# A change to a kernel

A Trainium2 kernel in Tile for eight cores. Each change is traced through the code before it is run; then its result is given, and at the end why.

## The inputs

From the reference program:

~~~python
D_MODEL = 2048
BATCH = 1
SEQ = 512
DEPTH = 1
BRANCH_W = D_MODEL // 2
HEAD_DIM = 128
N_HEADS_A = BRANCH_W // HEAD_DIM
DH_A = HEAD_DIM // 2
DV_A = HEAD_DIM
N_HEADS_B = BRANCH_W // HEAD_DIM
N_KV_B = N_HEADS_B // 4
GROUP_B = N_HEADS_B // N_KV_B
DH_B = HEAD_DIM
ROPE_THETA = 10000.0
GRID_W = 64
Q_BLOCK = 128
EPS = 1e-6
COL_SIZES = (
    N_HEADS_A * 2 * DH_A,
    N_HEADS_A * 2 * DH_A,
    N_HEADS_A * DV_A,
    BRANCH_W,
    N_HEADS_B * DH_B,
    N_KV_B * DH_B,
    N_KV_B * DH_B,
    BRANCH_W,
    D_MODEL,
    D_MODEL,
)
COL_TOTAL = int(sum(COL_SIZES))
SPLIT_POINTS = tuple(int(c) for c in np.cumsum(COL_SIZES)[:-1])
kernel_name = "hybrid_gated_diffattn_axialgqa_block"
_drawn_inputs = setup_float32
def setup_float32(seed: int = 0) -> dict:
    key = jax.random.key(0)
    ks = jax.random.split(key, 16)
    f32 = jnp.float32
    x = jax.random.normal(ks[0], (BATCH, SEQ, D_MODEL), f32)
    norm_g = 1.0 + 0.01 * jax.random.normal(ks[1], (DEPTH, D_MODEL), f32)
    w_in = jax.random.normal(ks[2], (DEPTH, D_MODEL, COL_TOTAL), f32) * D_MODEL ** -0.5
    lambda_q1 = 0.1 * jax.random.normal(ks[3], (DEPTH, DH_A), f32)
    lambda_k1 = 0.1 * jax.random.normal(ks[4], (DEPTH, DH_A), f32)
    lambda_q2 = 0.1 * jax.random.normal(ks[5], (DEPTH, DH_A), f32)
    lambda_k2 = 0.1 * jax.random.normal(ks[6], (DEPTH, DH_A), f32)
    subln_g = 1.0 + 0.01 * jax.random.normal(ks[7], (DEPTH, DV_A), f32)
    q_norm_g = 1.0 + 0.01 * jax.random.normal(ks[8], (DEPTH, DH_B), f32)
    k_norm_g = 1.0 + 0.01 * jax.random.normal(ks[9], (DEPTH, DH_B), f32)
    w_out_a = jax.random.normal(ks[10], (DEPTH, BRANCH_W, D_MODEL), f32) * BRANCH_W ** -0.5
    w_out_b = jax.random.normal(ks[11], (DEPTH, BRANCH_W, D_MODEL), f32) * BRANCH_W ** -0.5
    w_o = jax.random.normal(ks[12], (DEPTH, D_MODEL, D_MODEL), f32) * D_MODEL ** -0.5
    final_g = 1.0 + 0.01 * jax.random.normal(ks[13], (D_MODEL,), f32)
    return {"x": x, "norm_g": norm_g, "w_in": w_in,
            "lambda_q1": lambda_q1, "lambda_k1": lambda_k1,
            "lambda_q2": lambda_q2, "lambda_k2": lambda_k2,
            "subln_g": subln_g, "q_norm_g": q_norm_g, "k_norm_g": k_norm_g,
            "w_out_a": w_out_a, "w_out_b": w_out_b, "w_o": w_o, "final_g": final_g}
def setup_float32(seed=0):
    import zlib
    import numpy as np
    out = dict(_drawn_inputs(seed))
    spreads = {}
    factors = {'norm_g': 8.0,
     'lambda_q1': 8.0,
     'lambda_k1': 5.961,
     'lambda_q2': 8.0,
     'lambda_k2': 2.728,
     'subln_g': 8.0,
     'q_norm_g': 8.0,
     'k_norm_g': 8.0,
     'final_g': 5.551}
    for name, (base, spread) in spreads.items():
        noise = np.random.default_rng([zlib.crc32(name.encode()), seed]).standard_normal(out[name].shape)
        drawn = base * np.exp(spread * noise) if base else spread * noise
        out[name] = __import__('jax').numpy.asarray(drawn.astype(out[name].dtype))
    for name, factor in factors.items():
        out[name] = (out[name] * factor).astype(out[name].dtype)
    return out
def setup_inputs():
    return {k: jnp.asarray(v).astype(jnp.bfloat16) for k, v in setup_float32(0).items()}
~~~

## The kernel

This version passes the check below.

~~~python
import numpy as np
from concourse import mybir
import concourse.bass as bass
from concourse.libnrt import (
    PhysicalAddress,
    get_dma_mask_from_physical,
    logical_to_physical_core_id,
)
from concourse.masks import make_identity
BF = mybir.dt.bfloat16
F16 = mybir.dt.float16
F32 = mybir.dt.float32
I32 = mybir.dt.int32
AF = mybir.ActivationFunctionType
OP = mybir.AluOpType
AX = mybir.AxisListType
EPS = 1e-6
GROUPS = [list(range(8))]
def input_shard_spec():
    return {}
def _tables():
    inv = 1.0 / (10000.0 ** (np.arange(0, 64, 2, dtype=np.float32) / np.float32(64)))
    s = np.arange(512, dtype=np.float32)
    angs = [s[:, None] * inv, np.floor(s / 64)[:, None] * inv, (s % 64)[:, None] * inv]
    cos = np.concatenate([np.concatenate([np.cos(a), np.cos(a)], 1) for a in angs], 1)
    sin = np.concatenate([np.concatenate([-np.sin(a), np.sin(a)], 1) for a in angs], 1)
    both = np.stack([cos, sin], 1).reshape(4, 128, 2, 192).transpose(1, 2, 0, 3)
    return np.ascontiguousarray(both.reshape(128, 2 * 4 * 192)).astype(np.float16)
def _kv_tables():
    full = _tables().reshape(128, 2, 4, 192)
    out = np.zeros((8, 128, 514), np.float16)
    for r in range(8):
        if r < 4:
            half = full[:, :, :, 64 + 64 * (r % 2):128 + 64 * (r % 2)]
            out[r, :, 512] = 1
        else:
            half = np.zeros((128, 2, 4, 64), np.float16)
            half[:, 0] = 1
            out[r, :, 513] = 1
        out[r, :, :512] = half.reshape(128, 512)
    return out
def kernel(tc, ins, outs):
    nc = tc.nc
    x, w = ins["x"], ins["w_in"]
    tab = nc.inline_tensor(_tables(), name="ropetab")
    kvtab = nc.inline_tensor(_kv_tables(), name="kvtab")
    out = outs[0]
    pid_sp = nc.sync.partition_id()
    o128 = nc.sync.snap(pid_sp * 128)
    o64 = nc.sync.snap(pid_sp * 64)
    o256 = nc.sync.snap(pid_sp * 256)
    ohalf = nc.sync.snap((pid_sp % 2) * 64)
    g2p = nc.gpsimd.snap((nc.gpsimd.partition_id() // 4) * 2)
    with (
        tc.sbuf_pool(name="sb", bufs=1) as sb,
        tc.psum_pool(name="ps", bufs=1) as ps,
        tc.manual_schedule(
            engines={
                mybir.EngineType.PE, mybir.EngineType.DVE, mybir.EngineType.Activation,
                mybir.EngineType.Pool,
            }
        ),
    ):
        def t(shape, dt, name, bufs=None, tag=None):
            kw = {}
            if bufs:
                kw = dict(bufs=bufs, tag=tag or name)
            return sb.tile(shape, dt, name=name, **kw)
        def acc(name, tag="f"):
            return ps.tile([128, 512], F32, name=name, tag=tag, bufs=2)
        def po(name, shape=(128, 512)):
            return ps.tile(list(shape), F32, name=name, tag="o", bufs=2)
        turn = [0]
        def bank(name):
            turn[0] += 1
            return ps.tile([128, 512], F32, name=name, tag=("tp", "kv")[turn[0] % 2], bufs=1)
        def rsqrt_steps(dst, src, n, scale, tagp):
            v = t([128, n], F32, tagp + "_v")
            h = t([128, n], F32, tagp + "_h")
            y = t([128, n], F32, tagp + "_y")
            q = t([128, n], F32, tagp + "_q")
            nc.vector.tensor_scalar(v[:], src, scale, EPS, op0=OP.mult, op1=OP.add)
            yield
            nc.vector.tensor_scalar(
                y[:].bitcast(I32), v[:].bitcast(I32), 1, None, op0=OP.logical_shift_right
            )
            nc.vector.tensor_scalar(h[:], v[:], -0.5, None, op0=OP.mult)
            yield
            nc.vector.tensor_scalar(
                y[:].bitcast(I32), y[:].bitcast(I32), -1.0, float(0x5F3759DF),
                op0=OP.mult, op1=OP.add,
            )
            for it in range(2):
                yield
                nc.vector.tensor_tensor(q[:], y[:], y[:], op=OP.mult)
                yield
                nc.vector.tensor_tensor(q[:], q[:], h[:], op=OP.mult)
                yield
                nc.vector.scalar_tensor_tensor(
                    dst if it == 1 else y[:], q[:], 1.5, y[:], op0=OP.add, op1=OP.mult
                )
        def rsqrt(*args):
            for _ in rsqrt_steps(*args):
                pass
        xt = t([128, 4, 2048], BF, "xt", bufs=1, tag="xm")
        gn16 = t([16, 128], BF, "gn16")
        w1 = t([128, 16, 4, 128], BF, "w1", bufs=1, tag="w1")
        wkv = t([128, 16, 64], BF, "wkv")
        wz = t([128, 16, 2, 128], BF, "wz", bufs=1, tag="wz")
        wg = t([128, 16, 2, 256], BF, "wg", bufs=1, tag="wg")
        rt = t([128, 2, 4, 192], F16, "rt", bufs=1, tag="rt")
        lam4 = t([128, 4, 64], BF, "lam4")
        gq = t([128, 128], BF, "gq")
        gk = t([128, 64], BF, "gk")
        kt = t([128, 514], F16, "kt")
        gs = t([128, 128], BF, "gs")
        gf = t([128, 256], BF, "gf")
        xr = x[0].rearrange("(s p) d -> p s d", p=128)
        wr = w[0].rearrange("(k p) c -> p k c", p=128)
        def load_x(c):
            nc.sync.dma_start(
                out=xt[:, :, c * 256:(c + 1) * 256], in_=xr[:, :, c * 256:(c + 1) * 256]
            )
        def load_gate(j, base, kk, n):
            ks = slice(n * kk, n * kk + n)
            nc.sync.dma_start(out=wg[:, ks, j, :], in_=wr[:, ks, bass.ds(o256 + base, 256)])
        def load_w1(k, n):
            ks = slice(k, k + n)
            for j, base in enumerate((4096, 0, 1024, 2048)):
                nc.sync.dma_start(
                    out=w1[:, ks, j, :], in_=wr[:, ks, bass.ds(o128 + base, 128)]
                )
        load_x(0)
        nc.scalar.dma_start(out=gn16[:], in_=ins["norm_g"][0].rearrange("(k p) -> k p", p=128))
        load_x(1)
        for c in range(8):
            ks = slice(2 * c, 2 * c + 4)
            if c % 2 == 0:
                load_gate(0, 6656, c // 2, 4)
            load_w1(2 * c, 2)
            if c % 2 == 0:
                nc.sync.dma_start(out=wkv[:, ks, :], in_=wr[:, ks, bass.ds(o64 + 5120, 64)])
            if c < 6:
                load_x(c + 2)
            if c == 5:
                nc.sync.dma_start(out=kt[:], in_=kvtab[bass.ds(pid_sp, 1), :, :].rearrange("r p c -> (r p) c"))
                nc.sync.dma_start(
                    out=gk[:], in_=ins["k_norm_g"][0, bass.ds(ohalf, 64)].partition_broadcast(128)
                )
        def load_small():
            nc.scalar.dma_start(out=rt[:], in_=tab[:, :].rearrange("p (a s c) -> p a s c", a=2, s=4))
            for tl, n in ((gq, "q_norm_g"), (gs, "subln_g")):
                nc.scalar.dma_start(out=tl[:], in_=ins[n][0].partition_broadcast(128))
            for j, n in enumerate(("lambda_q1", "lambda_k1", "lambda_q2", "lambda_k2")):
                nc.scalar.dma_start(out=lam4[:, j, :], in_=ins[n][0].partition_broadcast(128))
        for kk in range(2):
            for j, base in enumerate((3072, 5632)):
                ks = slice(8 * kk, 8 * kk + 8)
                nc.sync.dma_start(
                    out=wz[:, ks, j, :], in_=wr[:, ks, bass.ds(o128 + base, 128)]
                )
        idb = t([128, 128], BF, "idb")
        idh = t([128, 128], F16, "idh")
        onesh = t([128, 128], F16, "onesh")
        epst = t([128, 1], F32, "epst")
        nc.vector.memset(epst[:], EPS)
        warm = t([128, 512], BF, "warm", bufs=1, tag="junk")
        nc.vector.memset(warm[:], 0.0)
        wp = bank("wp")
        for i in range(8):
            nc.tensor.matmul(wp[:], warm[:, 0:128], warm[:], start=True, stop=True)
        make_identity(nc, idb[:])
        fallt = t([128, 4, 8, 129], F32, "fallt")
        nc.gpsimd.memset(fallt[:], 0.0)
        nc.vector.tensor_copy(idh[:], idb[:])
        nc.vector.memset(onesh[:], 1.0)
        xpb = [
            b[:].bitcast(BF).rearrange("p (h s c) -> p h s c", h=2, s=4)[:, 0]
            for b in (bank("xpb0"), po("xpb1"))
        ]
        nc.tensor.transpose(xpb[1][:, 0, 0:16], gn16[:], idb[0:16, 0:16])
        gT = t([128, 16], F32, "gT")
        nc.vector.tensor_copy(gT[:], xpb[1][:, 0, 0:16])
        xT = t([128, 16, 512], F16, "xT")
        qkv = [acc(f"qkv{s}", "sf"[s % 2]) for s in range(4)]
        kvp = bank("kvp")
        gpa = po("gpa")
        junk = t([128, 512], BF, "junk", bufs=1, tag="junk")
        ss = t([128, 4, 4], F32, "ss")
        def xpose(k):
            for s in range(4):
                nc.tensor.transpose(xpb[k % 2][:, s, :], xt[:, s, k * 128:(k + 1) * 128], idb[:])
            src = xpb[k % 2].rearrange("p a b -> p (a b)")
            nc.vector.tensor_scalar(xT[:, k, :], src, gT[:, k:k + 1], None, op0=OP.mult)
        def squares(h):
            for s in range(4):
                nc.scalar.activation(
                    junk[:], xt[:, s, h * 512:(h + 1) * 512], AF.Square, accum_out=ss[:, s, h:h + 1]
                )
        def proj_gate(k):
            nc.tensor.matmul(
                gpa[:], wg[:, k, 0, 0:128], xT[:, k, :], start=(k == 0), stop=(k == 15)
            )
        def proj_kv(k, s):
            nc.tensor.matmul(
                kvp[:, s * 64:(s + 1) * 64], xT[:, k, s * 128:(s + 1) * 128], wkv[:, k, :],
                start=(k == 0 and s == 0), stop=(k == 15), skip_group_check=True,
            )
        def proj(k, s):
            nc.tensor.matmul(
                qkv[s][:], xT[:, k, s * 128:(s + 1) * 128], w1[:, k].rearrange("p a b -> p (a b)"),
                start=(k == 0), stop=(k == 15),
            )
        TAIL = 12
        for h in range(4):
            squares(h)
            if h == 1:
                load_small()
        for k in range(4):
            xpose(k)
        done = 4
        for k in range(TAIL):
            proj_gate(k)
            for s in range(4):
                proj(k, s)
                if s == 1 and k == 10:
                    xpose(done)
                    done += 1
            for s in range(4):
                proj_kv(k, s)
            if done < 16:
                xpose(done)
                done += 1
        assert done == 16
        sst = t([128, 4], F32, "sst")
        nc.vector.reduce_sum(sst[:], ss[:], axis=AX.X)
        rstd = t([128, 4], F32, "rstd")
        rsqrt(rstd[:], sst[:], 4, 1.0 / 2048, "rx")
        hrstd = t([128, 4], F32, "hrstd")
        dgr = t([128, 4, 128], F16, "dgr")
        nlam = t([128, 1], F32, "nlam")
        def rest_of_stats():
            nc.vector.tensor_scalar(hrstd[:], rstd[:], 0.5, None, op0=OP.mult)
            for s in range(4):
                nc.vector.tensor_scalar(dgr[:, s, :], idh[:], rstd[:, s:s + 1], None, op0=OP.mult)
            lprod = t([128, 2, 64], F32, "lprod")
            nc.vector.tensor_tensor(lprod[:], lam4[:, 0::2, :], lam4[:, 1::2, :], op=OP.mult)
            lsum = t([128, 2], F32, "lsum")
            nc.vector.reduce_sum(lsum[:], lprod[:], axis=AX.X)
            lexp = t([128, 2], F32, "lexp")
            nc.scalar.activation(lexp[:], lsum[:], AF.Exp)
            nc.vector.scalar_tensor_tensor(
                nlam[:], lexp[:, 1:2], -0.2, lexp[:, 0:1], op0=OP.add, op1=OP.subtract
            )
        tabf = t([128, 2, 4, 384], F16, "tabf")
        tabk = t([128, 2, 4, 64], F16, "tabk")
        def swapped(ap):
            return ap.rearrange("p (b h f) -> p b h f", h=2, f=32)[:, :, ::-1, :]
        def blocks(ap):
            return ap.rearrange("p (b h f) -> p b h f", h=2, f=32)
        gsw = t([128, 128], BF, "gsw")
        flags = t([128, 2], F32, "flags")
        ge = t([128, 64], F32, "ge")
        gesw = t([128, 64], F32, "gesw")
        nc.gpsimd.tensor_copy(flags[:], kt[:, 512:514])
        nc.gpsimd.tensor_scalar(
            ge[:], gk[:], flags[:, 0:1], flags[:, 1:2], op0=OP.mult, op1=OP.add
        )
        nc.gpsimd.tensor_copy(blocks(gesw[:]), swapped(ge[:]))
        for a, gg in ((0, ge), (1, gesw)):
            nc.gpsimd.tensor_tensor(
                tabk[:, a], kt[:, 256 * a:256 * a + 256].rearrange("p (s c) -> p s c", s=4),
                gg[:].unsqueeze(1).to_broadcast([128, 4, 64]), op=OP.mult,
            )
        nc.gpsimd.tensor_copy(blocks(gsw[:]), swapped(gq[:]))
        for a, gg in ((0, gq), (1, gsw)):
            nc.gpsimd.tensor_copy(
                tabf[:, a, :, 128:384].rearrange("p s (b c) -> p s b c", b=4),
                rt[:, a, :, 0:64].unsqueeze(2).to_broadcast([128, 4, 4, 64]),
            )
            nc.gpsimd.tensor_tensor(
                tabf[:, a, :, 0:128], rt[:, a, :, 64:192],
                gg[:].unsqueeze(1).to_broadcast([128, 4, 128]), op=OP.mult,
            )
        wts = t([128, 32, 256], BF, "wts", bufs=1, tag="w1")
        woa, wob, wo = wts[:, 0:8], wts[:, 8:16], wts[:, 16:32]
        def load_out(dst, n, k, m):
            nc.sync.dma_start(
                out=dst[:, k:k + m],
                in_=ins[n][0].rearrange("(k p) c -> p k c", p=128)[:, k:k + m, bass.ds(o256, 256)],
            )
        xres = t([128, 4, 256], BF, "xres")
        kvm = t([128, 256], F16, "kvm")
        kvx = t([128, 264], F16, "kvx")
        kvall = t([128, 8, 264], F16, "kvall")
        oallA = t([128, 8, 512], BF, "oallA")
        oallB = t([128, 8, 512], BF, "oallB")
        mallt = t([128, 2, 8, 512], BF, "mallt", bufs=1, tag="xm")
        mall = [mallt[:, h] for h in range(2)]
        def send(cc, j, dst, src):
            inc = cc.remote_dma_broadcast_einops(
                dst, src, remote_sem=cc.sems[j], repeat="R p f -> S p R f"
            )
            cc.wait_inc(cc.sems[j], inc, acquire=[dst])
        X = t([128, 4, 512], F16, "X")
        R = t([128, 4, 384], F16, "R")
        qTA = t([128, 512], F16, "qTA")
        kTA = t([128, 512], F16, "kTA")
        kqTB = t([128, 2, 512], F16, "kqTB")
        kTB, qTB = kqTB[:, 0], kqTB[:, 1]
        ssqk = t([128, 8], F32, "ssqk")
        ssp = t([128, 4], F32, "ssp")
        rqk = t([128, 8], F32, "rqk")
        scq = t([128, 4], F32, "scq")
        ZA = t([128, 4, 128], BF, "ZA")
        ZB = t([128, 4, 128], BF, "ZB")
        thg = t([128, 2, 2, 512], BF, "thg")
        rbc = t([128, 512], F16, "rbc")
        Rq = t([128, 4, 128], F16, "Rq")
        def rope(s):
            nc.scalar.activation(X[:, s, :], qkv[s][:], AF.Copy, scale=rstd[:, s:s + 1])
            t1 = t([128, 384], F16, "t1", bufs=2)
            t2 = t([128, 384], F16, "t2", bufs=2)
            nc.vector.tensor_tensor(t1[:], X[:, s, 0:384], tabf[:, 0, s, :], op=OP.mult)
            nc.vector.tensor_tensor(
                blocks(t2[:]), swapped(X[:, s, 0:384]), blocks(tabf[:, 1, s, :]), op=OP.mult
            )
            nc.vector.tensor_tensor(R[:, s, :], t1[:], t2[:], op=OP.add)
            jq = t([128, 128], F16, "jq", bufs=2)
            nc.scalar.activation(jq[:], X[:, s, 0:128], AF.Square, accum_out=ssqk[:, s:s + 1])
        def halves(b, dt=F16):
            return b[:].bitcast(dt).rearrange("p (h s c) -> p h s c", h=2, s=4)
        def rope_T(s):
            for j in range(2):
                nc.tensor.transpose(rT[j][:, s, :], R[:, s, (j + 1) * 128:(j + 2) * 128], idh[:])
        def flat(ap):
            return ap.rearrange("p a b -> p (a b)")
        later = []
        def z_post(s, zp):
            th_z = t([128, 256], F32, "th_z", bufs=2)
            zs = t([128, 256], F32, "zs", bufs=2)
            za = t([128, 128], F32, "za", bufs=2)
            def one():
                nc.scalar.activation(th_z[:], zp[:, 0:256], AF.Tanh, scale=hrstd[:, s:s + 1])
            def two():
                nc.vector.scalar_tensor_tensor(
                    zs[:], th_z[:], 1.0, zp[:, 0:256], op0=OP.add, op1=OP.mult
                )
                nc.gpsimd.tensor_scalar(ZB[:, s, :], zs[:, 128:256], hrstd[:, s:s + 1], None, op0=OP.mult)
                nc.gpsimd.tensor_scalar(za[:], zs[:, 0:128], hrstd[:, s:s + 1], 0.8, op0=OP.mult, op1=OP.mult)
                nc.gpsimd.tensor_tensor(ZA[:, s, :], za[:], gs[:], op=OP.mult)
            later.append([one, two])
        def gate_act(b, c, src):
            gt = t([128, 512], F32, "gt", bufs=2)
            def one():
                nc.vector.tensor_tensor(gt[:], src, rbc[:], op=OP.mult)
            def two():
                nc.scalar.activation(thg[:, b, c, :], gt[:], AF.Tanh, scale=0.5)
            later.append([one, two])
        def run_later(n=1):
            for _ in range(n):
                for steps in list(later):
                    steps.pop(0)()
                    if not steps:
                        later.remove(steps)
        def filler():
            for s in range(4):
                zp = acc(f"zp{s}")
                for k in range(16):
                    nc.tensor.matmul(
                        zp[:, 0:256], xT[:, k, s * 128:(s + 1) * 128],
                        wz[:, k].rearrange("p a b -> p (a b)"), start=(k == 0), stop=(k == 15),
                    )
                    if k == 15:
                        z_post(s, zp)
                    yield 1
            for b, c in ((0, 1), (1, 0), (1, 1)):
                gp = acc(f"gp{b}{c}")
                for k in range(16):
                    nc.tensor.matmul(
                        gp[:], wg[:, k, b, c * 128:(c + 1) * 128], xT[:, k, :],
                        start=(k == 0), stop=(k == 15),
                    )
                    if k == 15:
                        gate_act(b, c, gp[:])
                    yield 2
        fillit = filler()
        filled = [0]
        def fill(n):
            while n > 0:
                step = next(fillit, None)
                if step is None:
                    return
                n -= step
                filled[0] += step
        denA = t([128, 4, 2], F32, "denA")
        denB = t([128, 4], F32, "denB")
        vB = t([128, 4, 128], F16, "vB")
        kn = t([128, 4, 128], F16, "kn")
        def a_score(q, h):
            sp = acc(f"sA{q}{h}", "s")
            nc.tensor.matmul(
                sp[:], qTA[64 * h:64 * h + 64, q * 128:(q + 1) * 128],
                kTA[64 * h:64 * h + 64, :], start=True, stop=True,
            )
            return sp
        def row_max(sp):
            nb = t([128, 1], F32, "nb", bufs=4)
            nc.vector.reduce_max(nb[:], sp[:], axis=AX.X, negate=True)
            return nb
        def expo(sp, nb, h, den):
            P = t([128, 512], BF, f"P{h}", bufs=2)
            nc.scalar.activation(P[:], sp[:], AF.Exp, bias=nb[:], accum_out=den)
            return P
        def a_T(q, P1, P2, dg):
            pt = bank(f"ptA{q}")
            for kb in range(4):
                ks = slice(kb * 128, (kb + 1) * 128)
                nc.tensor.matmul(pt[:, ks], P1[:, ks], dg[:, 0], start=True, stop=False)
                nc.tensor.matmul(pt[:, ks], P2[:, ks], dg[:, 1], start=False, stop=True)
            return pt
        def pv(o, q, PT, V):
            for kb in range(4):
                nc.tensor.matmul(
                    o[:, q * 128:(q + 1) * 128], PT[:, kb * 128:(kb + 1) * 128], V(kb),
                    start=(kb == 0), stop=(kb == 3),
                )
        def kv_own():
            nc.vector.tensor_tensor(
                kvm[:].rearrange("p (s c) -> p s c", s=4),
                kvp[:, 0:256].rearrange("p (s c) -> p s c", s=4),
                rstd[:].unsqueeze(2).to_broadcast([128, 4, 64]), op=OP.mult,
            )
            for s in range(4):
                jk = t([128, 64], F16, "jk", bufs=2)
                nc.scalar.activation(
                    jk[:], kvm[:, s * 64:(s + 1) * 64], AF.Square, accum_out=ssp[:, s:s + 1]
                )
            k1 = t([128, 256], F16, "k1")
            k2 = t([128, 256], F16, "k2")
            nc.vector.tensor_tensor(k1[:], kvm[:], flat(tabk[:, 0]), op=OP.mult)
            nc.vector.tensor_tensor(blocks(k2[:]), swapped(kvm[:]), blocks(flat(tabk[:, 1])), op=OP.mult)
            nc.vector.tensor_tensor(kvx[:, 0:256], k1[:], k2[:], op=OP.add)
            hi = kvx[:, 256:260].bitcast(BF)
            nc.vector.tensor_copy(hi, ssp[:])
            nc.vector.tensor_tensor(kvx[:, 260:264].bitcast(BF), ssp[:], hi, op=OP.subtract)
        def b_kv_steps():
            nc.gpsimd.tensor_copy(
                vB[:].rearrange("p s (i c) -> p i s c", i=2),
                kvall[:, bass.ds(g2p + 4, 2), 0:256].rearrange("p i (s c) -> p i s c", s=4),
            )
            kst = t([128, 2, 8], BF, "kst")
            nc.gpsimd.tensor_copy(kst[:], kvall[:, bass.ds(g2p, 2), 256:264].bitcast(BF))
            nc.vector.reduce_sum(
                ssqk[:, 4:8], kst[:].rearrange("p i (h s) -> p s (i h)", h=2), axis=AX.X
            )
            yield
            yield from rsqrt_steps(rqk[:], ssqk[:], 8, 1.0 / 128, "rqk")
            yield
            nc.vector.tensor_scalar(scq[:], rqk[:, 0:4], 128.0 ** -0.5, None, op0=OP.mult)
            nc.gpsimd.tensor_tensor(
                kn[:].rearrange("p s (i c) -> p i s c", i=2),
                kvall[:, bass.ds(g2p, 2), 0:256].rearrange("p i (s c) -> p i s c", s=4),
                rqk[:, 4:8].unsqueeze(1).unsqueeze(3).to_broadcast([128, 2, 4, 64]), op=OP.mult,
            )
            nc.gpsimd.tensor_tensor(
                Rq[:], R[:, :, 0:128], scq[:].unsqueeze(2).to_broadcast([128, 4, 128]), op=OP.mult
            )
        def b_qkT():
            pk = halves(bank("pk"))
            for j, src in enumerate((kn, Rq)):
                for s in range(4):
                    nc.tensor.transpose(pk[:, j, s, :], src[:, s, :], idh[:])
            nc.vector.tensor_copy(
                kqTB[:].rearrange("p a b -> p (a b)"), pk.rearrange("p j s c -> p (j s c)")
            )
        def b_score(q):
            sp = acc(f"sB{q}", "s")
            nc.tensor.matmul(sp[:], qTB[:, q * 128:(q + 1) * 128], kTB, start=True, stop=True)
            return sp
        def b_T(q, PB):
            pt = halves(bank(f"ptB{q}"), BF)[:, 0]
            for kb in range(4):
                nc.tensor.transpose(pt[:, kb, :], PB[:, kb * 128:(kb + 1) * 128], idb[:])
            PT = t([128, 512], BF, "PT", bufs=2)
            nc.vector.tensor_copy(PT[:], flat(pt))
            return PT
        ro = t([128, 4], F32, "ro")
        so = t([128, 4], F32, "so")
        def subln_steps():
            ri = t([128, 4], F32, "ri")
            sn = t([128, 4], F32, "sn")
            nc.vector.tensor_tensor(ri[:], denA[:, :, 0], denA[:, :, 1], op=OP.mult)
            yield
            nc.vector.reciprocal(ri[:], ri[:])
            yield
            nc.vector.tensor_tensor(sn[:], ri[:], ri[:], op=OP.mult)
            yield
            nc.vector.tensor_tensor(sn[:], sn[:], so[:], op=OP.mult)
            yield
            yield from rsqrt_steps(ro[:], sn[:], 4, 1.0 / 128, "ro")
            yield
            nc.vector.tensor_tensor(ro[:], ro[:], ri[:], op=OP.mult)
        def o_square(oA, q):
            jo = t([128, 128], BF, "jo", bufs=2)
            nc.scalar.activation(jo[:], oA[:, q * 128:(q + 1) * 128], AF.Square, accum_out=so[:, q:q + 1])
        def gate_o(og, q, o, sc, Z):
            nc.vector.scalar_tensor_tensor(
                og[:, q, :], o[:, q * 128:(q + 1) * 128], sc[:, q:q + 1], Z[:, q, :],
                op0=OP.mult, op1=OP.mult,
            )
        def gate_T(p, og, q):
            nc.tensor.transpose(p[:, q, :], og[:, q, :], idb[:])
        def step(it, n):
            for _ in range(n):
                next(it, None)
        def load_late():
            load_out(woa, "w_out_a", 0, 2)
            for kk in range(4):
                load_gate(1, 8704, kk, 4)
            load_out(woa, "w_out_a", 2, 6)
            load_out(wob, "w_out_b", 0, 8)
            load_out(wo, "w_o", 0, 8)
            load_out(wo, "w_o", 8, 8)
            nc.sync.dma_start(out=xres[:], in_=xr[:, :, bass.ds(o256, 256)])
            nc.sync.dma_start(
                out=gf[:], in_=ins["final_g"][bass.ds(o256, 256)].partition_broadcast(128)
            )
        with tc.collective(
            replica_groups=GROUPS,
            shared_outs=[kvall[:], oallA[:], oallB[:], mallt[:], fallt[:]], sems=9,
        ) as cc:
            for k in range(TAIL, 16):
                for s in range(4):
                    proj_kv(k, s)
            kv_own()
            send(cc, 0, kvall[:], kvx[:])
            rest_of_stats()
            rbp = bank("rbp")
            for s in range(4):
                for k in range(TAIL, 16):
                    proj(k, s)
                if s == 3:
                    load_late()
                if s == 0:
                    for k in range(TAIL, 16):
                        proj_gate(k)
                    for i in range(4):
                        nc.tensor.matmul(
                            rbp[:, i * 128:(i + 1) * 128], onesh[:], dgr[:, i, :], start=True, stop=True
                        )
                    nc.scalar.copy(rbc[:], rbp[:])
                    rT = [halves(po("rTq"))[:, 0], halves(bank("rTk"))[:, 0]]
                rope(s)
                if s == 3:
                    rope_T(0)
            fill(3)
            rope_T(1)
            fill(5)
            rope_T(2)
            fill(5)
            rope_T(3)
            nc.scalar.copy(kTA[:], flat(rT[1]))
            nc.vector.tensor_scalar(qTA[:], flat(rT[0]), 0.125, None, op0=OP.mult)
            fill(5)
            sA = [a_score(0, 0), a_score(0, 1)]
            bkv = b_kv_steps()
            step(bkv, 3)
            oA = po("oA")
            oB = po("oB")
            vA = lambda kb: X[:, kb, 384:512]
            vBf = lambda kb: vB[:, kb, :]
            nb = [row_max(sA[0])]
            step(bkv, 1)
            nb.append(row_max(sA[1]))
            step(bkv, 2)
            gate_act(0, 0, gpa[:])
            P = [expo(sA[h], nb[h], h, denA[:, 0, h:h + 1]) for h in range(2)]
            run_later()
            fill(8)
            PTs = [None] * 4
            FA, FA2, FB = 4, 2, 4
            for q in range(4):
                nxt = [a_score(q + 1, 0)] if q < 3 else [b_score(0)]
                fill(FA)
                dg = t([128, 2, 128], BF, "dg", bufs=2)
                nc.vector.tensor_scalar(
                    dg[:, 1], idb[:], denA[:, q, 0:1], nlam[:], op0=OP.mult, op1=OP.mult
                )
                nbn = [row_max(nxt[0])]
                nc.vector.tensor_scalar(dg[:, 0], idb[:], denA[:, q, 1:2], None, op0=OP.mult)
                step(bkv, 2)
                nxt.append(a_score(q + 1, 1) if q < 3 else b_score(1))
                fill(FA2)
                if q > 0:
                    pv(oA, q - 1, PTs[q - 1], vA)
                pt = a_T(q, P[0], P[1], dg)
                nbn.append(row_max(nxt[1]))
                if q < 3:
                    P = [expo(nxt[h], nbn[h], h, denA[:, q + 1, h:h + 1]) for h in range(2)]
                else:
                    P = [expo(nxt[h], nbn[h], 0, denB[:, h:h + 1]) for h in range(2)]
                PTs[q] = t([128, 512], BF, "PT", bufs=2)
                nc.scalar.copy(PTs[q][:], pt[:])
                step(bkv, 4)
                if q == 2:
                    b_qkT()
                run_later()
            ogA = t([128, 4, 128], BF, "ogA")
            ogB = t([128, 4, 128], BF, "ogB")
            rdB = t([128, 4], F32, "rdB")
            sub = subln_steps()
            PTb = [None] * 4
            for q in range(4):
                PTb[q] = b_T(q, P[0])
                P = P[1:]
                if q == 0:
                    fill(2)
                    pv(oA, 3, PTs[3], vA)
                else:
                    pv(oB, q - 1, PTb[q - 1], vBf)
                    fill(2)
                if q < 2:
                    sp = b_score(q + 2)
                    nbq = row_max(sp)
                    P.append(expo(sp, nbq, 0, denB[:, q + 2:q + 3]))
                if q == 1:
                    for i in range(4):
                        o_square(oA, i)
                if q >= 1:
                    step(sub, 5)
                run_later()
                fill(FB)
            pv(oB, 3, PTb[3], vBf)
            fill(64 - filled[0])
            step(sub, 100)
            run_later(2)
            pA = halves(bank("oTA"), BF)[:, 0]
            pB = halves(bank("oTB"), BF)[:, 0]
            oTA = t([128, 512], BF, "oTsA")
            oTB = t([128, 512], BF, "oTsB")
            for q in range(4):
                gate_o(ogA, q, oA, ro, ZA)
            nc.vector.reciprocal(rdB[:], denB[:])
            fill(8)
            for q in range(4):
                gate_T(pA, ogA, q)
            nc.scalar.copy(oTA[:], flat(pA))
            send(cc, 1, oallA[:], oTA[:])
            for q in range(4):
                gate_o(ogB, q, oB, rdB, ZB)
            fill(8)
            for q in range(4):
                gate_T(pB, ogB, q)
            nc.scalar.copy(oTB[:], flat(pB))
            send(cc, 2, oallB[:], oTB[:])
            fill(16)
            run_later(2)
            fill(32)
            run_later(2)
            fill(1000)
            run_later(2)
            sqd = t([128, 1], F32, "sqd")
            nc.scalar.activation(sqd[:], epst[:], AF.Sqrt)
            for h in range(2):
                hs = slice(h * 256, (h + 1) * 256)
                ys = []
                for b, (wt, oall) in enumerate(((woa, oallA), (wob, oallB))):
                    y = acc(f"y{h}{b}", "fs"[b])
                    for c in range(2):
                        for k in range(8):
                            nc.tensor.matmul(
                                y[:, c * 256:(c + 1) * 256], wt[:, k, c * 128:(c + 1) * 128],
                                oall[:, k, hs], start=(k == 0), stop=(k == 7),
                            )
                    m = t([128, 2, 256], BF, f"m{b}", bufs=2)
                    nc.vector.scalar_tensor_tensor(
                        m[:], thg[:, b, :, hs], 1.0, y[:].rearrange("p (c s) -> p c s", c=2),
                        op0=OP.add, op1=OP.mult,
                    )
                    ys.append(m)
                mT = t([128, 512], BF, "mT", bufs=2)
                nc.vector.tensor_tensor(
                    mT[:], ys[0][:].rearrange("p c s -> p (c s)"), ys[1][:].rearrange("p c s -> p (c s)"), op=OP.add
                )
                send(cc, 3 + h, mall[h], mT[:])
            ots = t([128, 4, 8, 256], BF, "ots", bufs=1, tag="wg")
            def send_to_first(s, fin):
                for arm in tc.SwitchCoreId([mybir.EngineType.Pool], n=512):
                    rank = arm.logical % 8
                    phys = [
                        logical_to_physical_core_id(
                            arm.logical - rank + r, arm.node_id_4, trn_type="TRN2"
                        )
                        for r in range(8)
                    ]
                    masks = [get_dma_mask_from_physical(p, phys[0]) for p in phys[1:]]
                    to = PhysicalAddress.from_phys(phys[0], node_id=arm.node_id_4)
                    if rank > 0:
                        cc.remote_dma(
                            fallt[:, s, rank], fin, remote_sem=cc.sems[5 + s],
                            pid=to.pnc, routing_id=to.rid, dma_engine_mask=masks[rank - 1],
                        )
                    else:
                        cc.wait_inc(
                            cc.sems[5 + s], sum(bin(m).count("1") for m in masks),
                            acquire=[fallt[:, s]],
                        )
            def project_rows(s):
                h, sl = s // 2, s % 2
                yo = acc(f"yo{s}")
                for k in range(16):
                    lo = (k % 2) * 256 + sl * 128
                    nc.tensor.matmul(
                        yo[:, 0:256], mall[h][:, k // 2, lo:lo + 128],
                        wo[:, k, :], start=(k == 0), stop=(k == 15),
                    )
                fin = fallt[:, s, 0]
                xn = t([128, 256], F32, "xn", bufs=2)
                jf = t([128, 256], BF, "jf", bufs=2)
                nc.vector.scalar_tensor_tensor(
                    xn[:], yo[:, 0:256], 0.5, xres[:, s, :], op0=OP.mult, op1=OP.add
                )
                nc.scalar.activation(jf[:], xn[:], AF.Square, accum_out=fin[:, 128:129])
                yield
                nc.vector.tensor_tensor(fin[:, 0:128].bitcast(BF), xn[:], gf[:], op=OP.mult)
                send_to_first(s, fin)
                yield
            fs = t([128, 4], F32, "fs")
            fr = t([128, 4], F32, "fr")
            def finish_rows(s):
                fall = fallt[:, s]
                ot = ots[:, s]
                r = fr[:, s:s + 1]
                nc.vector.reduce_sum(fs[:, s:s + 1], fall[:, :, 128], axis=AX.X)
                nc.scalar.activation(r, fs[:, s:s + 1], AF.Sqrt, bias=epst[:], scale=1.0 / 2048)
                yield
                nc.vector.reciprocal(r, r)
                yield
                n = 2 if s == 3 else 1
                for i in range(n):
                    rs = slice(i * 8 // n, (i + 1) * 8 // n)
                    nc.vector.tensor_scalar(ot[:, rs], fall[:, rs, 0:128].bitcast(BF), r, None, op0=OP.mult)
                yield
            def store_rows(s):
                n = 2 if s == 3 else 1
                for i in range(n):
                    rs = slice(i * 8 // n, (i + 1) * 8 // n)
                    nc.sync.dma_start(
                        out=out[0, s * 128:(s + 1) * 128, i * 2048 // n:(i + 1) * 2048 // n],
                        in_=ots[:, s, rs].rearrange("p r c -> p (r c)"),
                    )
            pr = [project_rows(s) for s in range(4)]
            fi = [finish_rows(s) for s in range(4)]
            for it in (
                pr[0], pr[0], pr[1], pr[1], fi[0], pr[2], fi[0], pr[2], fi[0], fi[1], pr[3],
                pr[3], fi[1], fi[1], fi[2], fi[2], fi[2], fi[3], fi[3], fi[3],
            ):
                next(it)
            with tc.If(pid_sp == 0):
                for s in range(4):
                    store_rows(s)
~~~

## The check

Each version is built for the chip and then run in the instruction-level simulator with its race detector on. The run must end, and the outputs must be finite and agree with the reference within bounds. A version can fail by a data race, a semaphore race, a deadlock, NaN or inf, wrong values, a read of memory that it has not written, or a refusal by the build. The simulator fills memory that was never written with NaN and refuses most reads of bytes that still belong to an earlier tile. Tile gives a tile its slot at its first write; tiles of one tag take their slots in the order in which the code first writes them, while other ready work may be reordered; a deadlock over slots is found when the kernel is built. The race detector takes semaphore waits and drains, with what follows from them, as order. Queue order serves between TensorE's matmuls and transposes, except in the row-tile case below; on another engine it does not order a compute instruction's write after an earlier compute instruction's read, whatever the distance. It also counts as data races, when nothing orders them, two engines on one PSUM bank and 32-partition quadrant, reads included; two matmuls from different row tiles of one tiling mode into one bank and quadrant; and two Pool instructions in which different Q7 cores both read or both write the same 16 partitions, the cores being counted from each operand's start partition. A wait on an engine's compute instruction covers its earlier compute instructions. Most reads of SBUF or PSUM bytes last written under another tensor's name are refused, padding included.

## Change 1, to the kernel above

~~~diff
--- before.py
+++ after.py
@@ -245,8 +245,9 @@
                 nc.vector.tensor_scalar(dgr[:, s, :], idh[:], rstd[:, s:s + 1], None, op0=OP.mult)
             lprod = t([128, 2, 64], F32, "lprod")
             nc.vector.tensor_tensor(lprod[:], lam4[:, 0::2, :], lam4[:, 1::2, :], op=OP.mult)
-            lsum = t([128, 2], F32, "lsum")
             nc.vector.reduce_sum(lsum[:], lprod[:], axis=AX.X)
+        lsum = t([128, 2], F32, "lsum")
+        def lam():
             lexp = t([128, 2], F32, "lexp")
             nc.scalar.activation(lexp[:], lsum[:], AF.Exp)
             nc.vector.scalar_tensor_tensor(
@@ -364,7 +365,11 @@
                     if not steps:
                         later.remove(steps)
         def filler():
+            def free_bank():
+                while len(later) > 1:
+                    run_later()
             for s in range(4):
+                free_bank()
                 zp = acc(f"zp{s}")
                 for k in range(16):
                     nc.tensor.matmul(
@@ -375,6 +380,7 @@
                         z_post(s, zp)
                     yield 1
             for b, c in ((0, 1), (1, 0), (1, 1)):
+                free_bank()
                 gp = acc(f"gp{b}{c}")
                 for k in range(16):
                     nc.tensor.matmul(
@@ -384,6 +390,7 @@
                     if k == 15:
                         gate_act(b, c, gp[:])
                     yield 2
+        FA, FA2, FB, FB2 = (4, 5, 5, 8), (4, 3, 3, 4), (6, 4, 4, 4), (4, 4, 4, 4)
         fillit = filler()
         filled = [0]
         def fill(n):
@@ -537,32 +544,34 @@
             send(cc, 0, kvall[:], kvx[:])
             rest_of_stats()
             rbp = bank("rbp")
+            for k in range(TAIL, 16):
+                proj_gate(k)
             for s in range(4):
                 for k in range(TAIL, 16):
                     proj(k, s)
                 if s == 3:
                     load_late()
-                if s == 0:
-                    for k in range(TAIL, 16):
-                        proj_gate(k)
+                if s == 1:
                     for i in range(4):
                         nc.tensor.matmul(
                             rbp[:, i * 128:(i + 1) * 128], onesh[:], dgr[:, i, :], start=True, stop=True
                         )
-                    nc.scalar.copy(rbc[:], rbp[:])
                     rT = [halves(po("rTq"))[:, 0], halves(bank("rTk"))[:, 0]]
                 rope(s)
+                if s == 1:
+                    nc.scalar.copy(rbc[:], rbp[:])
                 if s == 3:
                     rope_T(0)
-            fill(3)
+            fill(2)
             rope_T(1)
-            fill(5)
+            fill(6)
             rope_T(2)
-            fill(5)
+            fill(7)
             rope_T(3)
             nc.scalar.copy(kTA[:], flat(rT[1]))
             nc.vector.tensor_scalar(qTA[:], flat(rT[0]), 0.125, None, op0=OP.mult)
-            fill(5)
+            lam()
+            fill(6)
             sA = [a_score(0, 0), a_score(0, 1)]
             bkv = b_kv_steps()
             step(bkv, 3)
@@ -574,15 +583,13 @@
             step(bkv, 1)
             nb.append(row_max(sA[1]))
             step(bkv, 2)
-            gate_act(0, 0, gpa[:])
             P = [expo(sA[h], nb[h], h, denA[:, 0, h:h + 1]) for h in range(2)]
             run_later()
-            fill(8)
+            fill(11)
             PTs = [None] * 4
-            FA, FA2, FB = 4, 2, 4
             for q in range(4):
                 nxt = [a_score(q + 1, 0)] if q < 3 else [b_score(0)]
-                fill(FA)
+                fill(FA[q])
                 dg = t([128, 2, 128], BF, "dg", bufs=2)
                 nc.vector.tensor_scalar(
                     dg[:, 1], idb[:], denA[:, q, 0:1], nlam[:], op0=OP.mult, op1=OP.mult
@@ -591,7 +598,7 @@
                 nc.vector.tensor_scalar(dg[:, 0], idb[:], denA[:, q, 1:2], None, op0=OP.mult)
                 step(bkv, 2)
                 nxt.append(a_score(q + 1, 1) if q < 3 else b_score(1))
-                fill(FA2)
+                fill(FA2[q])
                 if q > 0:
                     pv(oA, q - 1, PTs[q - 1], vA)
                 pt = a_T(q, P[0], P[1], dg)
@@ -600,37 +607,39 @@
                     P = [expo(nxt[h], nbn[h], h, denA[:, q + 1, h:h + 1]) for h in range(2)]
                 else:
                     P = [expo(nxt[h], nbn[h], 0, denB[:, h:h + 1]) for h in range(2)]
+                run_later()
+                if q == 0:
+                    gate_act(0, 0, gpa[:])
                 PTs[q] = t([128, 512], BF, "PT", bufs=2)
                 nc.scalar.copy(PTs[q][:], pt[:])
                 step(bkv, 4)
                 if q == 2:
+                    fill(2)
                     b_qkT()
                 run_later()
             ogA = t([128, 4, 128], BF, "ogA")
             ogB = t([128, 4, 128], BF, "ogB")
             rdB = t([128, 4], F32, "rdB")
             sub = subln_steps()
+            step(sub, 3)
             PTb = [None] * 4
             for q in range(4):
                 PTb[q] = b_T(q, P[0])
                 P = P[1:]
-                if q == 0:
-                    fill(2)
-                    pv(oA, 3, PTs[3], vA)
-                else:
-                    pv(oB, q - 1, PTb[q - 1], vBf)
-                    fill(2)
                 if q < 2:
                     sp = b_score(q + 2)
                     nbq = row_max(sp)
                     P.append(expo(sp, nbq, 0, denB[:, q + 2:q + 3]))
-                if q == 1:
+                fill(FB[q])
+                if q == 0:
+                    pv(oA, 3, PTs[3], vA)
                     for i in range(4):
                         o_square(oA, i)
-                if q >= 1:
-                    step(sub, 5)
+                else:
+                    pv(oB, q - 1, PTb[q - 1], vBf)
+                    step(sub, 4)
                 run_later()
-                fill(FB)
+                fill(FB2[q])
             pv(oB, 3, PTb[3], vBf)
             fill(64 - filled[0])
             step(sub, 100)
~~~

### Trace

**Step 1. The hunks in order.**
- `lsum` becomes a tile of `kernel`. The Exp and the `nlam` op move from `rest_of_stats` into a new `lam()`.
- `filler` gains `free_bank()`, called before each `acc` of tag "f".
- `FA, FA2, FB, FB2` become tuples of four.
- `proj_gate(12..15)`, writing `gpa` (tag "o"), moves in front of the `proj` loop.
- The `rbp` matmuls and the `rTq`, `rTk` tiles move from s == 0 to s == 1. The `rbc` copy goes after `rope(1)`.
- Fill counts become 2, 6, 7, 6 and 11, and `lam()` is called after `qTA`.
- `gate_act(0, 0, gpa[:])` moves into q == 0. Each q gains a `run_later()`, and q == 2 gains a `fill(2)`.
- `step(sub, 3)` runs before the B loop. In that loop `b_score` comes before the pv, `o_square` moves to q == 0, and the sub steps become 4.

**Step 2. `lsum` and `lam`.** Is any name or byte used before it exists? `rest_of_stats` writes `lsum` through the closure. The line `lsum = t([128, 2], F32, "lsum")` runs in `kernel` well before `rest_of_stats()` is called inside the collective. `lam()` reads `lsum` after that and writes `nlam`. The first reader of `nlam` is the `dg[:, 1]` op at q = 0, which follows `lam()` in the code. The operands are SBUF F32, on ACT and VectorE as before. The order holds.

**Step 3. `proj_gate` and the tag "o".** The first writes of the tag come as xpb1, gpa, rTq, oA, oB in two slots. `gpa` still receives k = 0..11, then 12..15 with `stop=(k == 15)`, each once. rTq's first write is in `rope_T(0)`, and every reader of xpb1 is traced long before. oA is first written by `pv(oA, 0, ...)` at q = 1. It needs gpa's or rTq's slot.

rTq's last reader is the `qTA` op. gpa's last reader is `one()` of `gate_act(0, 0)`, which is now appended in the middle of q = 0. Is it traced before oA's first write? The `run_later()` that ends q = 0 pops it, so it is. Whichever slot is taken, all its readers stand earlier in the code.

**Step 4. `rbp` and the alternating banks.** `bank` is called for wp (kv), xpb0 (tp), kvp (kv), rbp (tp), rTk (kv), ptA0 (tp), ptA1 (kv), ptA2 (tp), pk (kv), ptA3 (tp), ptB0 (kv), ptB1 (tp), and so on. The order has not changed.

rbp takes xpb0's bank after the transposes have been read. rTk takes kvp's bank, and the kvp reader in `kv_own()` precedes it. ptA0 needs rbp's reader, `nc.scalar.copy(rbc[:], rbp[:])`, which now follows `rope(1)` and is traced long before `a_T(0, ...)`. `dgr` is written by `rest_of_stats()` before the matmuls at s == 1. `rbc` is first read by a `gate_act` step, at q = 0. All of these close.

**Step 5. `filler` by hand.** The risk is an "f" slot being reused before the reader of its old tile has been issued. That could make PE wait on a VectorE or ACT op which itself stands behind PE work. The first writes run qkv1, qkv3, zp0, zp1, zp2, zp3, gp01, gp10, gp11. zp0 and zp1 follow the `rope(1)` and `rope(3)` copies.

- Fills 2, 6, 7, 6 reach 21 units. zp0 ends at 16 and appends z0. zp1 starts with one entry in `later`.
- `run_later()` traces one(z0). `fill(11)` reaches 32, and z1 is appended.
- q = 0: `fill(4)` resumes the generator. `free_bank` sees two entries, and one `run_later` traces two(z0) and one(z1). zp2 then takes zp0's bank with both readers traced. The count reaches 40. Next come two(z1), the gate append and the gate's one.
- q = 1: 45, then 48. z2 is appended, then gate two with z2 one, then z2 two.
- q = 2: zp3 starts at unit 49 with `later` empty and zp1 read. The count goes 53, 56, 58.
- q = 3: `fill(8)` ends zp3 at 64, appends z3 and starts gp01 in zp2's bank, already read. The count is 66, then 70. Both steps of z3 follow.
- B loop: 76, 80, 84, 88, 92, 96. At 96 gp01 ends and its entry is appended. At q = 3 gp10 starts in zp3's bank, already read. The count goes 100, 104.
- Fills of 8, 8, 16 and 32 exceed the remaining 56 units, and `free_bank` covers gp11.

Every entry has two steps and older entries pop first, so a survivor of `free_bank` is the newest. The bank two tiles back is therefore always read. The while loop ends because each pass pops steps.

**Step 6. Double-buffered tiles of the steps.** `th_z`, `zs`, `za` and `gt` have two slots each. At most two z entries and two gate entries are ever pending, and an older entry's `two()` is traced before a newer entry's in `list(later)`. No third first write precedes a release.

**Step 7. `fill(64 - filled[0])` with 104 filled.** The argument is -40, and `while n > 0` does nothing. All of ZA and ZB were produced by z3's steps at q = 3, before `gate_o`. `run_later(2)` flushes the rest.

**Step 8. The A loop's `P`, `PT` and "s".** PTs[q] needs PTs[q-2] read: `pv(oA, q - 2)` was traced at q - 1. The extra `run_later()` places tanh and VectorE ops between expo and the copy, and these depend only on earlier code. The `fill(2)` before `b_qkT()` adds matmuls to zp3 alone. `kn` and `Rq` need 11 steps of `bkv`: 3 + 1 + 2 + 2 + 4 = 12 by the end of q = 0.

**Step 9. The B loop.** PTb[0] takes PTs[2]'s slot, read by `pv(oA, 2)` at q = 3. PTb[1] at q = 1 needs `pv(oA, 3)`, traced at q = 0. PTb[2] needs `pv(oB, 0)` at q = 1, and PTb[3] needs `pv(oB, 1)` at q = 2.

`b_score(2)` needs sB0 read by its expo, done at q = 3 of the A loop. `b_score(3)` needs sB1's expo, done there too. The expo for B2 needs P0's slot of B0, read by `b_T(0, P[0])` just above. For B3 it is `b_T(1)`. No cycle appears.

**Step 10. `sub` and `so`.** Could `so` be read before it is written? `step(sub, 3)` runs the denA product, the reciprocal and `sn = ri*ri`. The fourth resume is `sn *= so`. It first runs at q = 1, after the four `o_square` calls at q = 0, which themselves follow `pv(oA, 3)`. `denA` is complete after q = 2 of the A loop. `ro` is finished before `gate_o`.

**Step 11. PSUM and engine order.** ACT reads oA only after the last matmul into it, through the tile's dependency. The Trainium skill's page on PSUM says two engines on one bank and quadrant collide even when both read. Here the pairs on one tile are tracked by bank, such as tanh then stt on zp. Score row tiles (64 rows) go to separate banks, and a reused bank is separated by its readers.

Semaphores and sends are untouched.

**Step 12. Weighing.** No fault was found. The riskiest new access is the delayed read of `gpa`, whose bank oA or oB needs. The `run_later()` at the end of q == 0 closes it before `pv(oA, 0, ...)`. For the "f" banks it is `while len(later) > 1`. The forecast is that the version passes.

Verdict before the run: it passes the check (chance of passing: 91 in 100).

### Result

The version passed the check.

## Why change 1 passed

A near version deadlocked:

~~~text
concourse.bass_interp.DeadlockException: Deadlock detected!
Tile zp2_688 (needed by I-689, InstMatmult from kernel.py::371) is waiting for a slot of tag 'f' of pool 'ps' (bufs=2); all of that tag's slots are held by zp0_606, zp1_637.
If the tiles on a line above must be live at the same time, raise bufs= for their tag or give some of them another tag.
Core 0, ins I-690, InstMatmult from kernel.py::371 deadlocked waiting for instruction I-689, InstMatmult from kernel.py::371 to start in instruction I-690
Core 0, ins I-691, InstMatmult from kernel.py::371 deadlocked waiting for instruction I-690, InstMatmult from kernel.py::371 to start in instruction I-691
[cut]
~~~

From that version to this one:

~~~diff
--- before.py
+++ after.py
@@ -366,5 +366,9 @@
                         later.remove(steps)
         def filler():
+            def free_bank():
+                while len(later) > 1:
+                    run_later()
             for s in range(4):
+                free_bank()
                 zp = acc(f"zp{s}")
                 for k in range(16):
@@ -377,4 +381,5 @@
                     yield 1
             for b, c in ((0, 1), (1, 0), (1, 1)):
+                free_bank()
                 gp = acc(f"gp{b}{c}")
                 for k in range(16):
@@ -603,4 +608,5 @@
                 else:
                     P = [expo(nxt[h], nbn[h], 0, denB[:, h:h + 1]) for h in range(2)]
+                run_later()
                 if q == 0:
                     gate_act(0, 0, gpa[:])
~~~

The place that could most easily have broken is the start of `zp2`. The fills 2 + 6 + 7 + 6 + 11 reach 32 units, so `zp0` and `zp1` hold both slots of tag "f". `later` then holds two entries: that of `zp0`, with `two()` still to come, and that of `zp1`, untouched. The first `fill(FA[q])` at q = 0 opens `zp2`. Here `while len(later) > 1:` finds two entries, and one `run_later()` issues `two()` of `zp0`, its last reader, before the first matmul of `zp2`.

The near version lacks that loop. Its message names the pair: `zp2_688`, needed by the matmul I-689, waits while `zp0_606` and `zp1_637` hold the slots. The likely cycle is that `two()` for `zp0` would come only from a `run_later()` later in q = 0, on VectorE behind `row_max(nxt[1])`. That reads a score whose matmul stands behind I-689 on TensorE.

The rule comes from the task's slot rule and the message: a slot is given at the first write, and when all of the tag's slots are held, on an engine kept in code order the last reader of at least one holder must not depend on work behind that write. The near build gave no program, so nothing reached a chip.

The trace in hindsight. The forecast was right. Step 5 decided it: `free_bank` "sees two entries, and one `run_later` traces two(z0) and one(z1)". Recounted, the counts 21, 32, 40, 48, 58, 70, 104 and the remaining 56 of 160 hold. By that count the loop acts only once, at `zp2`; each later tile finds at most one entry. The 11 steps of `bkv`, with 12 taken by the end of q = 0, the fourth resume of `sub` and the -40 also hold. 

Step 12 put the delayed read of `gpa` first and the tag "f" banks second; the near version broke at tag "f". The pass settles the slot doubts over `gpa`, `rbp` and the "PT" tiles at the build, and the doubt over `so` for the simulator only.

To carry over. When fill counts that interleave matmuls are raised, count units to each new tile of a two-slot PSUM tag, and check that the last reader of the tile two back is issued before its first write rather than behind work that waits on it.
